# A change to a kernel

A Trainium2 kernel in Tile. Each change is traced through the code before it is run; then its result is given, and at the end why.

## The inputs

From the reference program:

~~~python
D_MODEL = 1024
BATCH = 1
SEQ = 512
DEPTH = 2
GRID_W = 64
CTX_LEN = 256
HEAD_DIM = 64
BRANCH_WIDTH = D_MODEL // 2
FOURIER_GROUP_DIM = 64
FOURIER_GROUPS = BRANCH_WIDTH // FOURIER_GROUP_DIM
CONV_WIDTH = BRANCH_WIDTH
CONV_KERNEL = 31
GQA_Q_HEADS = BRANCH_WIDTH // HEAD_DIM
GQA_GROUP = 4
GQA_KV_HEADS = GQA_Q_HEADS // GQA_GROUP
DIFF_QK_DIM = HEAD_DIM
DIFF_V_DIM = 2 * HEAD_DIM
DIFF_HEADS = BRANCH_WIDTH // DIFF_V_DIM
N_BRANCH = 4
FFN_HIDDEN = -(-8 * D_MODEL // (3 * 256)) * 256
ROPE_BASE = 10000.0
AXIS_ROT_DIM = HEAD_DIM // 2
Q_BLOCK = 128
EPS = 1e-6
LN_EPS = 1e-5
_IN_SIZES = (BRANCH_WIDTH,
             2 * CONV_WIDTH,
             GQA_Q_HEADS * HEAD_DIM,
             GQA_KV_HEADS * HEAD_DIM,
             GQA_KV_HEADS * HEAD_DIM,
             DIFF_HEADS * 2 * DIFF_QK_DIM,
             DIFF_HEADS * 2 * DIFF_QK_DIM,
             DIFF_HEADS * DIFF_V_DIM,
             N_BRANCH * D_MODEL)
IN_COLS = sum(_IN_SIZES)
~~~

The reference program's inputs, by name, type and shape:

~~~text
x: float32 [1, 512, 1024]
c: float32 [1, 1024]
ctx: float32 [1, 256, 1024]
c_ctx: float32 [1024]
w_ada: float32 [2, 1024, 6144]
b_ada: float32 [2, 6144]
norm_mix: float32 [2, 1024]
w_in: float32 [2, 1024, 7936]
w_four: float32 [2, 512, 1024]
conv_w: float32 [2, 31, 512]
conv_b: float32 [2, 512]
conv_ln_g: float32 [2, 512]
conv_ln_b: float32 [2, 512]
w_conv: float32 [2, 512, 1024]
q_norm: float32 [2, 64]
k_norm: float32 [2, 64]
w_gqa: float32 [2, 512, 1024]
lam_q1: float32 [2, 64]
lam_k1: float32 [2, 64]
lam_q2: float32 [2, 64]
lam_k2: float32 [2, 64]
diff_norm: float32 [2, 128]
w_diff: float32 [2, 512, 1024]
w_out: float32 [2, 1024, 1024]
norm_ffn: float32 [2, 1024]
w_ffn1: float32 [2, 1024, 2816]
w_ffn3: float32 [2, 1024, 2816]
w_ffn2: float32 [2, 2816, 1024]
final_norm: float32 [1024]
~~~

## The kernel

This version passes the check below. Parts that the changes do not touch are left out, as marked.

~~~python
import math
from contextlib import ExitStack
import numpy as np
import concourse.bass as bass
import concourse.tile as tile
from concourse import mybir
from concourse.masks import make_identity
from concourse._compat import with_exitstack
F32 = mybir.dt.float32
F32R = mybir.dt.float32r
AF = mybir.ActivationFunctionType
ALU = mybir.AluOpType
AX = mybir.AxisListType
PSUM = bass.MemoryType.PSUM
DRAM = bass.MemoryType.DRAM
P = 128
D = 1024
NC_ = D // P
X = 512
CT = 256
NTOK = X + CT
DEPTH = 2
FF = 2816
NF = FF // P
KT = 31
EPS = 1e-6
LN_EPS = 1e-5
UB = X + KT - 1 + CT + KT - 1
AB = UB - (KT - 1)
CO = X + KT - 1
OFF_F, OFF_C, OFF_GQ, OFF_GK, OFF_GV, OFF_DQ, OFF_DK, OFF_DV, OFF_G = (
    0, 512, 1536, 2048, 2176, 2304, 2816, 3328, 3840)
def segs(lo, hi):
    out = []
    if lo < X:
        out.append((lo, min(hi, X), 0))
    if hi > X:
        out.append((max(lo, X), hi, 1))
    return out
@with_exitstack
def block_kernel(ctx: ExitStack, tc: tile.TileContext, x, c, ctx_in, c_ctx, w_ada, b_ada, norm_mix, w_in,
# ... lines 42 to 44 left out
    nc = tc.nc
    cp = ctx.enter_context(tc.tile_pool(name="cp", bufs=1))
    hp = ctx.enter_context(tc.tile_pool(name="hp", bufs=1))
    accp = ctx.enter_context(tc.tile_pool(name="accp", bufs=8))
    wp = ctx.enter_context(tc.tile_pool(name="wp", bufs=4))
    tp = ctx.enter_context(tc.tile_pool(name="tp", bufs=3))
    smp = ctx.enter_context(tc.tile_pool(name="smp", bufs=6))
    dp = ctx.enter_context(tc.tile_pool(name="dp", bufs=1, space=DRAM))
    def ttile(n=512, name="t"):
        t = tp.tile([P, 512], F32, tag="t", name=name)
        return t[:, :n]
    ident = cp.tile([P, P], F32, name="ident")
    make_identity(nc, ident)
    ones2 = cp.tile([P, 2], F32, name="ones2")
    nc.vector.memset(ones2, 1.0)
    half2 = cp.tile([P, 2], F32, name="half2")
    nc.vector.memset(half2, 0.0)
    nc.vector.memset(half2[0:64, 0:1], 1.0)
    nc.vector.memset(half2[64:128, 1:2], 1.0)
    mean1 = cp.tile([P, 1], F32, name="mean1")
    nc.vector.memset(mean1, 1.0 / 512)
    mhalf = cp.tile([P, 16], F32, name="mhalf")
    nc.vector.memset(mhalf, -0.5)
    cosT = cp.tile([P, X], F32, name="cosT")
    sinT = cp.tile([P, X], F32, name="sinT")
    cols = cp.tile([P, 4, P], F32, name="cols")
    sil = cp.tile([P, NC_, 32], F32, name="sil")
    neglam = cp.tile([P, DEPTH], F32, name="neglam")
    xd = dp.tile([NC_, P, NTOK], F32, name="xd")
    C_BADA, C_NM, C_NF = 0, 96, 112
    mods = {}
    def col(g, i):
        return cols[:, g, i:i + 1]
    psx = ctx.enter_context(ExitStack())
    def ada_steps(l, b, ptile, wtile):
        pa = ptile()
        for k in range(NC_):
            for j in range(4):
                w = wtile()
                c0 = b * 2048 + j * 512
                nc.sync.dma_start(w, w_ada[l, k * P:(k + 1) * P, c0:c0 + 512])
                nc.tensor.matmul(pa[32 * j:32 * j + 32, :512], lhsT=sil[:, k, :], rhs=w,
                                 start=(k == 0), stop=(k == NC_ - 1), tile_position=(0, 32 * j))
            yield
        row = ttile(name="adarow")
        nc.vector.tensor_copy(row, pa[:, :512])
        pt = ptile()
        for q in range(4):
            nc.tensor.transpose(pt[:, q * P:(q + 1) * P], row[:, q * P:(q + 1) * P], ident)
        if b == 0:
            mods[l] = cp.tile([P, 48, 2], F32, tag=f"mod{l}", name=f"mod{l}")
        m = mods[l]
        src = pt[:, :512].rearrange("p (q j r) -> p j q r", q=4, j=4, r=32)[:, :, :, 0:2]
# ... lines 98 to 101 left out
        def fold(o, cn):
            for r in range(2):
                nc.vector.tensor_scalar(m[:, o:o + 8, r], m[:, o:o + 8, r], 1.0, None, op0=ALU.add)
                nc.vector.tensor_mul(m[:, o:o + 8, r], m[:, o:o + 8, r], cols[:, 0, cn + 8 * l:cn + 8 * l + 8])
# ... lines 106 to 113 left out
    with ExitStack() as st:
        ip = st.enter_context(tc.tile_pool(name="ip", bufs=1, reuse_waits="tile"))
        ps = st.enter_context(tc.tile_pool(name="ips", bufs=8, space=PSUM, reuse_waits="tile"))
        rows = [ip.tile([P, P], F32, name=f"rows{g}") for g in range(4)]
# ... lines 118 to 134 left out
        xrow = ip.tile([P, 6, D], F32, name="xrow")
        nc.scalar.dma_start(xrow[:, 0:4], x.rearrange("o (t p) d -> p (o t) d", p=P))
        nc.scalar.dma_start(xrow[:, 4:6], ctx_in.rearrange("o (t p) d -> p (o t) d", p=P))
        for g in (3, 0, 1, 2):
            pc = ps.tile([P, 512], F32, tag="T", name="pc")
# ... lines 140 to 142 left out
        th = smp.tile([P, 16], F32, tag="sil", name="th")
# ... lines 144 to 152 left out
        for cch in range(NC_):
            xc = accp.tile([P, NTOK], F32, tag="acc", name="xT")
            for lo, hi in ((0, 384), (384, 768)):
                pt = ps.tile([P, 512], F32, tag="T", name="ptx")
# ... lines 157 to 160 left out
        for _ in ada_steps(0, 0, lambda: ps.tile([P, 512], F32, tag="T", name="pa"), lambda: ip.tile([P, 512], F32, tag="wada", name="wada", bufs=16)):
# ... lines 162 to 164 left out
        lamv = ip.tile([P, 4, DEPTH, 64], F32, name="lamv")
        for i, v in enumerate((lam_q1, lam_k1, lam_q2, lam_k2)):
            nc.scalar.dma_start(lamv[:, i], v.unsqueeze(0).to_broadcast([P, DEPTH, 64]))
        lq = ip.tile([P, 2, DEPTH, 64], F32, name="lq")
        ls = ip.tile([P, 2, DEPTH], F32, name="ls")
# ... lines 170 to 177 left out
    def rstd(stat, n, scale, eps, name="r"):
        v = smp.tile([P, 16], F32, tag="var", name="var")
        nc.vector.tensor_scalar(v[:, :n], stat, scale, eps, op0=ALU.mult, op1=ALU.add)
        r = smp.tile([P, 16], F32, tag="rst", name=name)
        nc.gpsimd.tensor_tensor(r[:, :n], v[:, :n], mhalf[:, :n], op=ALU.pow)
        return r
    def norm_range(bank, xs, h, mod, oA, oB, lo, hi):
        nt = (hi - lo) // P
        acc = ttile(hi - lo, "nacc")
# ... lines 187 to 193 left out
        pst = bank()
# ... lines 195 to 208 left out
    def wsplit(st, n):
        wh = wp.tile([P, 4, P], F32R, tag="wh", name="wh")
        nc.scalar.copy(wh[:, :n], st[:, :n])
        wl = wp.tile([P, 4, P], F32R, tag="wl", name="wl")
        lastv[0] = nc.vector.tensor_sub(wl[:, :n], st[:, :n], wh[:, :n]).ins
        return [(wh[:, i], wl[:, i]) for i in range(n)]
    def wload(W, r0, c0, nk):
        res = []
        for kb in range(0, nk, 4):
            n = min(4, nk - kb)
            s = wp.tile([P, 4, P], F32, tag="ws", name="ws", bufs=3)
            nc.sync.dma_start(s[:, :n], W[r0 + kb * P:r0 + (kb + n) * P, c0:c0 + P].rearrange("(c p) n -> p c n", p=P))
            res += wsplit(s, n)
        return res
    def mm3(o, ws, xh, xl):
        n = len(ws)
        for k in range(n):
            wh, wl = ws[k]
            nc.tensor.matmul(o, lhsT=wh, rhs=xh(k), start=(k == 0), stop=False)
            nc.tensor.matmul(o, lhsT=wh, rhs=xl(k), start=False, stop=False)
            nc.tensor.matmul(o, lhsT=wl, rhs=xh(k), start=False, stop=(k == n - 1))
    clk = [0.0]
    lastv = [None]
    def mm3g(o, ws, xh, xl):
        n = len(ws)
        cols_ = o.shape[-1]
        for k in range(n):
            wh, wl = ws[k]
            nc.tensor.matmul(o, lhsT=wh, rhs=xh(k), start=(k == 0), stop=False)
            nc.tensor.matmul(o, lhsT=wh, rhs=xl(k), start=False, stop=False)
            nc.tensor.matmul(o, lhsT=wl, rhs=xh(k), start=False, stop=(k == n - 1))
            if k % 2 == 1:
                clk[0] += 6 * cols_ / 2400.0
                yield 6 * cols_ / 2400.0
    def drain(g):
        for _ in g:
            pass
    for l in range(DEPTH):
        last = l == DEPTH - 1
        NT = X if last else NTOK
# ... lines 249 to 253 left out
        with ExitStack() as st:
            sp = st.enter_context(tc.tile_pool(name="sp", bufs=8, reuse_waits="tile"))
            pp = st.enter_context(tc.tile_pool(name="pp", bufs=1, space=PSUM, reuse_waits="tile"))
            def stile(shape, dt=F32, name="s"):
                n = 1
                for d in shape:
                    n *= d
                t = sp.tile([P, 2 * NTOK], dt, tag="s", name=name)
                v = t[:, :n]
                if len(shape) == 2:
                    v = v.rearrange("p (a b) -> p a b", a=shape[0])
                if len(shape) == 3:
                    v = v.rearrange("p (a b c) -> p a b c", a=shape[0], b=shape[1])
                return v
            def etile(n=NTOK, name="e"):
                t = sp.tile([P, NTOK], F32, tag="e", name=name, bufs=3)
                return t[:, :n]
            def fbank():
                return pp.tile([P, 512], F32, tag="f", name="pf", bufs=2)
            def bank():
                return pp.tile([P, 512], F32, tag="T", name="pT", bufs=2)
            def sbank():
                return pp.tile([P, 2, NTOK], F32, tag="S", name="pS", bufs=1)
            h = hp.tile([P, 2, NC_, NTOK], F32R, tag="h", name="h")
# ... lines 278 to 281 left out
            def hh(lo, hi):
                return (lambda k: h[:, 0, k, lo:hi]), (lambda k: h[:, 1, k, lo:hi])
            def gt_tile(n):
                t = sp.tile([P, halves[0][1]], F32, tag="g", name="tg", bufs=2)
                return t[:, :n]
            def unit(ws, lo, hi):
                o = fbank()
                mm3(o[:, :hi - lo], ws, *hh(lo, hi))
                return o[:, :hi - lo]
            r52 = [(0, X)] if last else [(0, X), (X, NTOK)]
            NU = X + KT - 1 if last else UB
            NA = X if last else AB
            def utile(n, name):
                return sp.tile([P, NU], F32, tag="u", name=name, bufs=5)[:, :n]
# ... lines 296 to 299 left out
            NTAP = 5
# ... lines 301 to 303 left out
                def tap(t):
                    if t == 0:
                        box["a"] = utile(NA, "ca")
                        ca.append(box["a"])
                    a = box["a"]
                    u = ub[cch][:, t:t + NA]
                    w = cols[:, cw, 4 * t + cch:4 * t + cch + 1]
                    if t == 0:
                        nc.vector.tensor_scalar(a, u, w, col(3, 4 * l + cch), op0=ALU.mult, op1=ALU.add)
                    else:
                        nc.vector.scalar_tensor_tensor(a, u, w, a, op0=ALU.mult, op1=ALU.add)
                tapq.extend((lambda t=t: tap(t)) for t in range(KT))
            def run_taps(n):
                with tc.issue_after(lastv[0]):
                    for _ in range(min(n, len(tapq))):
                        tapq.pop(0)()
# ... lines 320 to 336 left out
            NR = 384 if not last else 256
            zs = stile([4, NR], name="zs")
            zd = stile([4, NR], name="zd")
            zm = smp.tile([P, 4, 2], F32, tag="zm", name="zm", bufs=1)
# ... lines 341 to 367 left out
            def gate_units(b, yh):
                res = []
                for n in range(NC_):
                    box = {}
                    for hi_, (lo, hi) in enumerate(halves):
                        def f(n=n, lo=lo, hi=hi, hi_=hi_, box=box):
                            if hi_ == 0:
                                box["g"] = wload(w_in[l], 0, OFF_G + b * D + n * P, NC_)
                                box["y"] = wload((w_four, w_conv, w_gqa, w_diff)[b][l], 0, n * P, 4)
                                if b == 0:
                                    macc.append(accp.tile([P, NTOK], F32, tag="acc", name="macc"))
                            pg = fbank()[:, :hi - lo]
                            yield from mm3g(pg, box["g"], *hh(lo, hi))
                            tg = gt_tile(hi - lo)
                            nc.scalar.activation(tg, pg, AF.Tanh, scale=0.5)
                            py = fbank()[:, :hi - lo]
                            yield from mm3g(py, box["y"], lambda k: yh[k][:, 0, lo:hi], lambda k: yh[k][:, 1, lo:hi])
                            m = macc[n][:, lo:hi]
                            if b == 0:
                                nc.vector.scalar_tensor_tensor(m, tg, 1.0, py, op0=ALU.add, op1=ALU.mult)
                            else:
                                nc.vector.scalar_tensor_tensor(tg, tg, 1.0, py, op0=ALU.add, op1=ALU.mult)
                                nc.vector.tensor_add(m, m, tg)
                        res.append(f)
                return res
            def rot_rope(src, o):
                rot = ttile(X, "rot")
                for bl in range(4):
                    nc.gpsimd.dma_start(rot[bl * 32:bl * 32 + 32], src[(bl ^ 1) * 32:(bl ^ 1) * 32 + 32, :X])
                nc.vector.tensor_mul(rot, rot, sinT)
                nc.vector.tensor_mul(src[:, :X], src[:, :X], cosT)
                nc.vector.tensor_add(o[:, :X], src[:, :X], rot)
            def split(src, n, name):
                y = stile([2, NTOK], F32R, name)
                nc.scalar.copy(y[:, 0, :n], src[:, :n])
                nc.vector.tensor_sub(y[:, 1, :n], src[:, :n], y[:, 0, :n])
                return y
            def split_q(e, n):
                y = stile([2, NTOK], F32R, "qhl")
                for a in range(2):
                    p0, p1 = slice(64 * a, 64 * a + 64), slice(64 - 64 * a, 128 - 64 * a)
                    nc.scalar.copy(y[p0, a, :n], e[p0, :n])
                    nc.vector.tensor_sub(y[p1, a, :n], e[p0, :n], y[p0, a, :n])
                return y
            def split_k(e):
                ys = [stile([2, NTOK], F32R, "khl") for _ in range(2)]
                for a in range(2):
                    p0, p1 = slice(64 * a, 64 * a + 64), slice(64 - 64 * a, 128 - 64 * a)
                    for p_ in (p0, p1):
                        nc.scalar.copy(ys[0][p_, a], e[p0])
                        nc.vector.tensor_sub(ys[1][p_, a], e[p0], ys[0][p0, a])
                return ys
            def qk_gqa(ws, hs, gcol, isq, res):
                n = hs[-1][1]
                e = sp.tile([P, NT], F32, tag="qe", name="qe", bufs=1) if isq else etile(name="ke")
                sqs = []
                for lo, hi in hs:
                    pu = fbank()[:, :hi - lo]
                    yield from mm3g(pu, ws, *hh(lo, hi))
                    sq = ttile(hi - lo, "sq")
                    nc.scalar.activation(sq, pu, AF.Square)
                    nc.scalar.activation(e[:, lo:hi], pu, AF.Copy, scale=gcol)
                    sqs.append((sq, lo, hi))
                rot_rope(e, e)
                yield None
                pst = bank()
                for sq, lo, hi in sqs:
                    for t in range(lo // P, hi // P):
# ... lines 436 to 439 left out
                if isq:
                    rq = smp.tile([P, 12], F32, tag="rq", name="rq", bufs=2)
# ... lines 442 to 453 left out
            def v_tok(ws, store):
                e = etile(name="vf")
                for lo, hi in kvh:
                    pu = fbank()[:, :hi - lo]
                    yield from mm3g(pu, ws, *hh(lo, hi))
                    nc.scalar.copy(e[:, lo:hi], pu)
                yield None
                for a, b in ((0, 4), (4, 6)):
                    pv = bank()
                    for t in range(a, b):
                        nc.tensor.transpose(pv[:, (t - a) * P:(t - a + 1) * P], e[:, t * P:(t + 1) * P], ident)
                    store(pv[:, :(b - a) * P], a, b)
            def scores(q, k, ks, t, ko, nk):
                S = sbank()
                for a in range(2):
                    cuts = [0, 512, NTOK] if a == 0 else [0, 256, NTOK]
                    for c0, c1 in zip(cuts, cuts[1:]):
                        c1 = min(c1, nk)
                        if c0 >= c1:
                            continue
                        for i in range(2):
                            clk[0] += (c1 - c0) / 2400.0
                            nc.tensor.matmul(S[:, a, c0:c1], lhsT=q[:, a, t * P:(t + 1) * P],
                                             rhs=k[i][:, ks[a], ko + c0:ko + c1], start=(i == 0), stop=(i == 1))
                return S
            def softmax_exp(S, nk, scale):
                nm = smp.tile([P, 2], F32, tag="nm", name="nm")
                ss = smp.tile([P, 2], F32, tag="ss", name="ss")
                nc.vector.reduce_max(nm, S[:, :, :nk], axis=AX.X, negate=True)
                if isinstance(scale, float):
                    nc.vector.tensor_scalar(nm, nm, scale, None, op0=ALU.mult)
                else:
                    nc.vector.tensor_mul(nm, nm, scale)
                es = []
                for a in range(2):
                    e = etile(nk, "e")
                    sc = scale if isinstance(scale, float) else scale[:, a:a + 1]
                    nc.scalar.activation(e, S[:, a, :nk], AF.Exp, bias=nm[:, a:a + 1], scale=sc, accum_out=ss[:, a:a + 1])
                    es.append(e)
                nc.vector.reciprocal(ss, ss)
                return es, ss
            def transp(e, pt, i, nkt):
                clk[0] += nkt * 0.107
                for a in range(0, nkt, 4):
                    b = min(nkt, a + 4)
                    pb = bank()
                    for t in range(a, b):
                        nc.tensor.transpose(pb[:, (t - a) * P:(t - a + 1) * P], e[:, t * P:(t + 1) * P], ident)
                    src = pb[:, :(b - a) * P].rearrange("p (t q) -> p t q", q=P)
                    nc.scalar.copy(pt[:, 0, a:b, i], src)
                    nc.vector.tensor_sub(pt[:, 1, a:b, i], src, pt[:, 0, a:b, i])
            def pttile():
                t = sp.tile([P, 2, 6, 2 * P], F32R, tag="pt", name="pt", bufs=1)
                return t, t.rearrange("p w k (i q) -> p w k i q", i=2)
            def krange(t):
                return (0, NTOK) if t < 4 else (X, CT)
            yc = []
            def conv_ln():
                chs = ca
                accs = [etile(name="cs")]
                rr = [(0, X, 0)] if last else [(0, X, 0), (X, NTOK, CO)]
                s = accs[0]
                for a, b, o in rr:
                    nc.vector.tensor_add(s[:, a:b], chs[0][:, o:o + b - a], chs[1][:, o:o + b - a])
                    for i in (2, 3):
                        nc.vector.tensor_add(s[:, a:b], s[:, a:b], chs[i][:, o:o + b - a])
                vs = etile(name="vs")
                yield None
                for a, b, o in rr:
                    pm = bank()
                    nc.tensor.matmul(pm[:, :b - a], lhsT=mean1.to_broadcast([P, P]), rhs=s[:, a:b], start=True, stop=True)
                    for i in range(4):
                        nc.vector.tensor_sub(chs[i][:, o:o + b - a], chs[i][:, o:o + b - a], pm[:, :b - a])
                        if i == 0:
                            nc.scalar.activation(vs[:, a:b], chs[i][:, o:o + b - a], AF.Square)
                        else:
                            q = ttile(b - a, "csq")
                            nc.scalar.activation(q, chs[i][:, o:o + b - a], AF.Square)
                            nc.vector.tensor_add(vs[:, a:b], vs[:, a:b], q)
                    yield None
                    pst = bank()
                    nt = (b - a) // P
                    for t in range(nt):
                        nc.tensor.matmul(pst[:, t:t + 1], lhsT=vs[:, a + t * P:a + (t + 1) * P], rhs=ones2[:, 0:1],
                                         start=True, stop=True)
                    r = rstd(pst[:, :nt], nt, 1.0 / 512, LN_EPS)
                    yield None
                    pr = bank()
                    for t in range(nt):
                        nc.tensor.transpose(pr[:, t * P:(t + 1) * P], r[:, t:t + 1].to_broadcast([P, P]), ident)
                    for i in range(4):
                        v = chs[i][:, o:o + b - a]
                        nc.vector.tensor_mul(v, v, pr[:, :b - a])
                for i in range(4):
                    for a, b, o in rr:
                        v = chs[i][:, o:o + b - a]
                        nc.scalar.activation(v, v, AF.Identity, scale=col(3, 8 + 4 * l + i), bias=col(3, 16 + 4 * l + i))
                        t = ttile(b - a, "ct")
                        nc.scalar.activation(t, v, AF.Tanh)
                        nc.vector.scalar_tensor_tensor(v, t, 1.0, v, op0=ALU.add, op1=ALU.mult)
            def conv_split():
                rr = [(0, X, 0)] if last else [(0, X, 0), (X, NTOK, CO)]
                for i in range(4):
                    y = stile([2, NTOK], F32R, "yc")
                    for a, b, o in rr:
                        v = ca[i][:, o:o + b - a]
                        nc.scalar.copy(y[:, 0, a:b], v)
                        nc.vector.tensor_sub(y[:, 1, a:b], v, y[:, 0, a:b])
                    yc.append(y)
            def ytile(name):
                return sp.tile([P, NT], F32, tag="y", name=name, bufs=4 if last else 2)
            def park(ys, name):
                if last:
                    return
                for i in range(2):
                    if i < len(ys) and not isinstance(ys[i], tuple):
                        d = dp.tile([P, NTOK], F32, name=f"{name}{i}")
                        nc.gpsimd.dma_start(d, ys[i])
                        ys[i] = (d,)
            def unpark(ys, name):
                res = [None] * 4
                for i in (2, 3, 0, 1):
                    y = ys[i]
                    if isinstance(y, tuple):
                        t = ytile(name)
                        nc.gpsimd.dma_start(t, y[0])
                        y = t
                    res[i] = split(y, NT, name)
                return res
            def proj_q(j, res):
                yield from qk_gqa(wload(w_in[l], 0, OFF_GQ + j * P, NC_), halves, col(3, 42 + l), True, res)
# ... lines 585 to 590 left out
            def store_vg(pv, a, b):
                src = pv.rearrange("p (t g d) -> p t g d", g=2, d=64)
                nc.scalar.copy(vg[:, a:b, :, 0:64], src)
                nc.vector.tensor_sub(vg[:, a:b, :, 64:128], src, vg[:, a:b, :, 0:64])
# ... lines 595 to 598 left out
            ust = sp.tile([P, 2, 3, X], F32, tag="pt", name="us", bufs=1)
            us = [ust[:, i] for i in range(2)]
            for kt, isd, so in nkt:
# ... lines 602 to 609 left out
                if mid:
                    gi = 1 if so else 0
                    pz = bank()
                    for cch in range(4):
                        nc.tensor.matmul(pz[0:1, cch * P:(cch + 1) * P], lhsT=zm[:, cch, gi:gi + 1], rhs=c64,
                                         start=True, stop=True)
                    nc.scalar.copy(us[kt // 3][0:1, kt % 3], pz[0:1])
            yhl = []
            for cch in range(4):
                y = stile([2, NTOK], F32R, "yf")
                po = bank()
                for kt in range(4):
                    nc.tensor.matmul(po, lhsT=us[kt // 3][:, kt % 3, cch * P:(cch + 1) * P], rhs=dft[kt // 2][:, kt % 2],
                                     start=(kt == 0), stop=(kt == 3))
                nc.scalar.copy(y[:, 0, 0:X], po)
                nc.vector.tensor_sub(y[:, 1, 0:X], po, y[:, 0, 0:X])
                if not last:
                    po = bank()
                    for kt in range(4, 6):
                        nc.tensor.matmul(po[:, :CT], lhsT=us[kt // 3][:, kt % 3, cch * P:(cch + 1) * P],
                                         rhs=dftb[:, 1 + kt - 4], start=(kt == 4), stop=(kt == 5))
                    nc.scalar.copy(y[:, 0, X:], po[:, :CT])
                    nc.vector.tensor_sub(y[:, 1, X:], po[:, :CT], y[:, 0, X:])
                yhl.append(y)
                run_taps(3)
            four_units = gate_units(0, yhl)
            kg = split_k(kgn[0])
            q0 = split_q(qs[0][0], NT)
            class Filler:
                def __init__(self, gens, cost, quanta):
                    self.g = list(gens)
                    self.rate = cost / quanta
                    self.b = 0.0
                    self.pend = []
                    self.side = []
                def pump(self):
                    for e in list(self.side):
                        if e[1] <= clk[0]:
                            try:
                                next(e[0])
                                e[1] = clk[0] + 2.5
                            except StopIteration:
                                self.side.remove(e)
                def park(self, g, gap=2.5):
                    self.side.append([g, clk[0] + gap])
                def done(self):
                    if self.pend:
                        self.g.insert(0, self.pend.pop(0))
                def chunk(self):
                    try:
                        c_ = next(self.g[0])
                    except StopIteration:
                        self.g.pop(0)
                        self.done()
                        return 0.0
                    if c_ is None:
                        self.park(self.g.pop(0))
                        self.done()
                        return 0.0
                    return c_
                def run(self, w):
                    self.b += self.rate * w
                    self.pump()
                    while self.g and self.b > 0.3:
                        self.b -= self.chunk()
                        self.pump()
                def flush(self):
                    while self.g:
                        self.chunk()
                        self.pump()
                    while self.side:
                        drain(self.side.pop(0)[0])
            def cost(nmm, rr):
                return sum(nmm * (hi - lo) / 2400.0 for lo, hi in rr)
            def pairup(us):
                k = len(halves)
                def both(i):
                    for f in us[i:i + k]:
                        yield from f()
                return [both(i) for i in range(0, len(us), k)]
            steps = [(j, t) for j in range(4) for t in range(nqt)]
            def wt(t):
                return 1.0 if t < 4 else 0.45
            def proj_dk(hd, box):
                ws = wload(w_in[l], 0, OFF_DK + hd * P, NC_)
                e = etile(name="kd")
                for lo, hi in kvh:
                    pu = fbank()[:, :hi - lo]
                    yield from mm3g(pu, ws, *hh(lo, hi))
                    nc.scalar.copy(e[:, lo:hi], pu)
                rot_rope(e, e)
                box["k"] = split_k(e)
            def proj_dq(hd, box):
                ws = wload(w_in[l], 0, OFF_DQ + hd * P, NC_)
                e = sp.tile([P, NT], F32, tag="qe", name="qe", bufs=1)
                for lo, hi in halves:
                    pu = fbank()[:, :hi - lo]
                    yield from mm3g(pu, ws, *hh(lo, hi))
                    nc.scalar.copy(e[:, lo:hi], pu)
                rot_rope(e, e)
                box["q"] = split_q(e, NT)
            def proj_dv(hd, box):
                def store_vd(pv, a, b):
                    if a == 0:
                        box["v"] = stile([2, 6, P], F32R, "vd")
                    v = box["v"]
                    src = pv.rearrange("p (t d) -> p t d", d=P)
                    nc.scalar.copy(v[:, 0, a:b], src)
                    nc.vector.tensor_sub(v[:, 1, a:b], src, v[:, 0, a:b])
                yield from v_tok(wload(w_in[l], 0, OFF_DV + hd * P, NC_), store_vd)
            def od_norm(o):
                sqs = []
                for lo, hi in halves:
                    sq = ttile(hi - lo, "osq")
                    nc.scalar.activation(sq, o[:, lo:hi], AF.Square)
                    sqs.append(sq)
                yield None
                rs = []
                for sq, (lo, hi) in zip(sqs, halves):
                    nt = (hi - lo) // P
                    pst = bank()
                    for t in range(nt):
                        nc.tensor.matmul(pst[:, t:t + 1], lhsT=sq[:, t * P:(t + 1) * P], rhs=ones2[:, 0:1],
                                         start=True, stop=True)
                    rs.append(rstd(pst[:, :nt], nt, 1.0 / P, EPS))
                yield None
                yield None
                for r, (lo, hi) in zip(rs, halves):
                    pr = bank()
                    for t in range((hi - lo) // P):
                        nc.tensor.transpose(pr[:, t * P:(t + 1) * P], r[:, t:t + 1].to_broadcast([P, P]), ident)
                    nc.vector.scalar_tensor_tensor(o[:, lo:hi], o[:, lo:hi], col(3, 40 + l),
                                                   pr[:, :hi - lo], op0=ALU.mult, op1=ALU.mult)
                    yield None
                hd = yd.index(o)
                if hd < 2:
                    park1(yd, hd, "ydd")
            def park1(ys, i, name):
                if last:
                    return
                d = dp.tile([P, NTOK], F32, name=f"{name}{i}")
                nc.gpsimd.dma_start(d, ys[i])
                ys[i] = (d,)
            yg, yd = [], []
            with tc.manual_schedule(engines={mybir.EngineType.PE}):
                fill = Filler([proj_q(1, qs[1])] + pairup(four_units), 8 * cost(36, halves) + 3 * cost(24, halves),
                              sum(wt(t) for _, t in steps) + 2.0)
                qcur = {0: (q0, qs[0][1])}
                box = {}
                def issue(i):
                    j, t = steps[i]
                    ko, nk = krange(t)
                    q, rq = qcur[j]
                    S = scores(q, kg, (j // 2, j // 2), t, ko, nk)
                    return softmax_exp(S, nk, rq[:, 2 * t:2 * t + 2])
                fill.run(1.4)
                nxt = issue(0)
                fill.run(0.6)
                for i, (j, t) in enumerate(steps):
                    run_taps(2)
                    if t == 0:
                        y = ytile("yg")
                        yg.append(y)
                    ko, nk = krange(t)
                    k0, nkt_ = ko // P, nk // P
                    es, ss = nxt
                    for a in range(2):
                        nc.vector.tensor_scalar(es[a], es[a], ss[:, a:a + 1], None, op0=ALU.mult)
                    if i + 1 < len(steps):
                        nxt = issue(i + 1)
                    else:
                        fill.flush()
                        drain(proj_dk(0, box))
                    if t % 2 == 0:
                        pvs = pp.tile([P, 512], F32, tag="pv", name="pv", bufs=1)
                    pt, pt5 = pttile()
                    for a in range(2):
                        transp(es[a], pt5, a, nkt_)
                        fill.run(wt(t) * (0.25 if a == 0 else 0.45))
                    if i + 1 == len(steps):
                        drain(proj_dq(0, box))
                    c0 = (t % 2) * 256
                    for w in range(2):
                        for kt in range(nkt_):
                            nc.tensor.matmul(pvs[:, c0:c0 + 256], lhsT=vg[:, k0 + kt, j // 2], rhs=pt[:, w, kt],
                                             start=(kt == 0 and w == 0), stop=(kt == nkt_ - 1 and w == 1))
                    if t % 2 == 1:
                        lo = (t - 1) * P
                        tb = ttile(512, "pvb")
                        nc.scalar.copy(tb[0:64], pvs[64:128])
                        for a in range(2):
                            sl = lambda z: z.rearrange("p (t a q) -> p a t q", t=2, a=2)[:, a]
                            nc.vector.tensor_add(y[64 * a:64 * a + 64, lo:lo + 256].rearrange("p (t q) -> p t q", t=2),
                                                 sl(tb[0:64]), sl(pvs[0:64]))
                    if t == nqt - 2 and j < 3:
                        assert len(qs[j + 1]) == 2, (j, t)
                        qcur[j + 1] = (split_q(qs[j + 1][0], NT), qs[j + 1][1])
                        if j < 2:
                            qs.append([])
                            fill.pend.append(proj_q(j + 2, qs[j + 2]))
                    clk[0] += nkt_ * 0.214
                    fill.run(wt(t) * 0.3)
                    if t == nqt - 1 and j < 2:
                        park1(yg, j, "ygd")
                run_taps(len(tapq))
                ygh = unpark(yg, "ygh")
                dv = proj_dv(0, box)
                for c_ in dv:
                    if c_ is None:
                        break
                gu = pairup(gate_units(2, ygh))
                per = sum(wt(t) for t in range(nqt - 1)) + 1.0
                fill = Filler(gu[:2], 2 * cost(36, halves), per)
                fill.park(conv_ln(), 0.0)
                drain(dv)
                def issue(i):
                    t = steps[i][1]
                    ko, nk = krange(t)
                    S = scores(box["q"], box["k"], (0, 1), t, ko, nk)
                    return softmax_exp(S, nk, 0.125)
                nxt = issue(0)
                fill.run(1.0)
                for i, (hd, t) in enumerate(steps):
                    if t == 0:
                        o = ytile("yd")
                        yd.append(o)
                        v = box["v"]
                    ko, nk = krange(t)
                    k0, nkt_ = ko // P, nk // P
                    es, ss = nxt
                    nc.vector.tensor_mul(ss[:, 1:2], ss[:, 1:2], neglam[:, l:l + 1])
                    nc.scalar.activation(es[1], es[1], AF.Copy, scale=ss[:, 1:2])
                    nc.vector.scalar_tensor_tensor(es[0], es[0], ss[:, 0:1], es[1], op0=ALU.mult, op1=ALU.add)
                    if t < nqt - 1:
                        nxt = issue(i + 1)
                        fill.run(wt(t) * 0.4)
                    elif hd < 3:
                        while fill.g:
                            fill.chunk()
                        drain(proj_dk(hd + 1, box))
                    if t % 2 == 0:
                        pt, pt5 = pttile()
                    transp(es[0], pt5, t % 2, nkt_)
                    if t < nqt - 1:
                        fill.run(wt(t) * 0.6)
                    elif hd < 3:
                        drain(proj_dq(hd + 1, box))
                        dv = proj_dv(hd + 1, box)
                        for c_ in dv:
                            if c_ is None:
                                break
                    if t % 4 == 0:
                        pvs = pp.tile([P, 512], F32, tag="pv", name="pv", bufs=1)
                    if t % 2 == 1:
                        c0 = (t % 4 - 1) * P
                        for i_, (vi, pi) in enumerate(((0, 0), (1, 0), (0, 1))):
                            for kt in range(nkt_):
                                nc.tensor.matmul(pvs[:, c0:c0 + 256], lhsT=v[:, vi, k0 + kt], rhs=pt[:, pi, kt],
                                                 start=(kt == 0 and i_ == 0), stop=(kt == nkt_ - 1 and i_ == 2))
                        clk[0] += nkt_ * 0.32
                    if t % 4 == 3 or t == nqt - 1:
                        lo = (t // 4) * 512
                        n = (t + 1) * P - lo
                        nc.scalar.copy(o[:, lo:lo + n], pvs[:, :n])
                    if t == nqt - 1:
                        fill.park(od_norm(o))
                        if hd < 3:
                            drain(dv)
                            nxt = issue(i + 1)
                            fill.g = gu[2 * hd + 2:2 * hd + 4]
                            fill.b = 0.0
                            fill.run(1.0)
                fill.flush()
            conv_split()
            ada = []
            if l == 0:
                ada = [ada_steps(0, b, lambda: sbank().rearrange("p a b -> p (a b)"), lambda: etile(512, "wada")) for b in (1, 2)]
            def dense(units):
                for f in units:
                    drain(f())
                    for _ in range(2):
                        if ada:
                            try:
                                next(ada[0])
                            except StopIteration:
                                ada.pop(0)
# ... lines 896 to 898 left out
        with ExitStack() as st:
            gp = st.enter_context(tc.tile_pool(name="gp", bufs=14, reuse_waits="tile"))
            pf = st.enter_context(tc.tile_pool(name="pf", bufs=1, space=PSUM, reuse_waits="tile"))
            def fbank():
                return pf.tile([P, 512], F32, tag="f", name="pf", bufs=5)
            def tbank():
                return pf.tile([P, 512], F32, tag="T", name="pT", bufs=2)
            mg = []
            xT = []
            oh = [(0, 256), (256, 512)] if last else [(0, X), (X, NTOK)]
            for n in range(NC_):
                mg.append(gp.tile([P, 2, NTOK], F32R, tag="g", name="mg"))
# ... lines 911 to 914 left out
            for n in range(NC_):
                xc = accp.tile([P, NTOK], F32, tag="acc", name="xT")
                nc.gpsimd.dma_start(xc[:, :NT], xd[n, :, :NT])
                xT.append(xc)
            def resid(pu, n, lo, hi, og):
                for a, b, rr in segs(lo, hi):
                    nc.vector.scalar_tensor_tensor(xT[n][:, a:b], pu[:, a - lo:b - lo], mod[:, og + n, rr:rr + 1],
                                                   xT[n][:, a:b], op0=ALU.mult, op1=ALU.add)
            h = hp.tile([P, 2, NC_, NTOK], F32R, tag="h", name="h")
# ... lines 924 to 931 left out
            if not last:
                ada = [ada_steps(l + 1, b, lambda: pf.tile([P, 512], F32, tag="ada", name="pa"),
                                 lambda: gp.tile([P, 512], F32, tag="wada", name="wada", bufs=4)) for b in range(3)]
            def ffn_up(f, g, rngs):
                w1 = wload(w_ffn1[l], 0, f * P, NC_)
                w3 = wload(w_ffn3[l], 0, f * P, NC_)
                for lo, hi in rngs:
                    p1 = fbank()[:, :hi - lo]
                    mm3(p1, w1, lambda k: h[:, 0, k, lo:hi], lambda k: h[:, 1, k, lo:hi])
                    t = gp.tile([P, 512], F32, tag="tf", name="tf", bufs=2)[:, :hi - lo]
# ... lines 942 to 948 left out
            for gi, grp_ in enumerate(groups):
                gt = []
                for f in grp_:
                    gt.append(gp.tile([P, 2, NTOK], F32R, tag="g", name="g"))
# ... lines 953 to 974 left out
            if last:
                gb = gp.tile([P, 2 * NTOK], F32, tag="g", name="gb")[:, :D]
                nc.gpsimd.dma_start(gb, final_norm.unsqueeze(0).to_broadcast([P, D]))
                for lo, hi in oh:
# ... lines 979 to 992 left out
                    for t in range(nt):
                        ot = gp.tile([P, 2 * NTOK], F32, tag="g", name="ot")
# ... lines 995 to 1002 left out
def _consts():
# ... lines 1004 to 1008 left out
    cs = np.cos(ang.astype(np.float64)).T
    sn = np.sin(ang.astype(np.float64)).T
    t_cos = np.tile(cs, (4, 1)).astype(np.float32)
    t_sin = np.concatenate([-sn, sn, -sn, sn], 0).astype(np.float32)
    def dft(L):
        n2 = L // 2
        k = np.arange(n2)[:, None]
        j = np.arange(L)[None, :]
        s = 1.0 / math.sqrt(L * 64)
        a = 2 * np.pi * ((k * j) % L) / L
        lo = -np.sin(a)
        lo[0] = 1.0 - 2.0 * (np.arange(L) % 2)
        return (np.concatenate([np.cos(a), lo], 0) * s).astype(np.float32)
# ... lines 1022 to 1026 left out
_INS = ['x', 'c', 'ctx', 'c_ctx', 'w_ada', 'b_ada', 'norm_mix', 'w_in', 'w_four', 'conv_w', 'conv_b', 'conv_ln_g',
        'conv_ln_b', 'w_conv', 'q_norm', 'k_norm', 'w_gqa', 'lam_q1', 'lam_k1', 'lam_q2', 'lam_k2', 'diff_norm',
        'w_diff', 'w_out', 'norm_ffn', 'w_ffn1', 'w_ffn3', 'w_ffn2', 'final_norm']
_CONSTS = ['t_cos', 't_sin', 't_dft', 't_dftc', 't_c64', 't_s64']
_OUTS = [((1, X, D), 'float32')]
def kernel(**inputs):
# ... lines 1033 to 1037 left out
    for name in _INS + _CONSTS:
        a = np.ascontiguousarray(consts[name] if name in consts else inputs[name])
        arrays[f"in_{name}_dram"] = a
        args.append(nc.dram_tensor(f"in_{name}_dram", a.shape, mybir.dt.from_np(a.dtype), kind="ExternalInput").ap())
    for i, (shape, dtype) in enumerate(_OUTS):
        args.append(nc.dram_tensor(f"out_{i}_dram", shape, mybir.dt.from_np(np.dtype(dtype)), kind="ExternalOutput").ap())
# ... lines 1044 to 1048 left out
~~~

## The check

Each version is built for the chip and then run in the instruction-level simulator with its race detector on. The run must end, and the outputs must be finite and agree with the reference within bounds. A version can fail by a data race, a semaphore race, a deadlock, NaN or inf, wrong values, a read of memory that it has not written, or a refusal by the build. The simulator fills memory that was never written with NaN and refuses most reads of bytes that still belong to an earlier tile. Tile gives a tile its slot at its first write; tiles of one tag take their slots in the order in which the code first writes them, while other ready work may be reordered; a deadlock over slots is found when the kernel is built.

## Change 1, to the kernel above

~~~diff
--- before.py
+++ after.py
@@ -48,7 +48,7 @@
     accp = ctx.enter_context(tc.tile_pool(name="accp", bufs=8))
     wp = ctx.enter_context(tc.tile_pool(name="wp", bufs=4))
     tp = ctx.enter_context(tc.tile_pool(name="tp", bufs=3))
-    smp = ctx.enter_context(tc.tile_pool(name="smp", bufs=6))
+    smp = ctx.enter_context(tc.tile_pool(name="smp", bufs=3))
     dp = ctx.enter_context(tc.tile_pool(name="dp", bufs=1, space=DRAM))
     def ttile(n=512, name="t"):
         t = tp.tile([P, 512], F32, tag="t", name=name)
@@ -393,7 +393,7 @@
             def rot_rope(src, o):
                 rot = ttile(X, "rot")
                 for bl in range(4):
-                    nc.gpsimd.dma_start(rot[bl * 32:bl * 32 + 32], src[(bl ^ 1) * 32:(bl ^ 1) * 32 + 32, :X])
+                    nc.scalar.dma_start(rot[bl * 32:bl * 32 + 32], src[(bl ^ 1) * 32:(bl ^ 1) * 32 + 32, :X])
                 nc.vector.tensor_mul(rot, rot, sinT)
                 nc.vector.tensor_mul(src[:, :X], src[:, :X], cosT)
                 nc.vector.tensor_add(o[:, :X], src[:, :X], rot)
@@ -490,7 +490,6 @@
                     sc = scale if isinstance(scale, float) else scale[:, a:a + 1]
                     nc.scalar.activation(e, S[:, a, :nk], AF.Exp, bias=nm[:, a:a + 1], scale=sc, accum_out=ss[:, a:a + 1])
                     es.append(e)
-                nc.vector.reciprocal(ss, ss)
                 return es, ss
             def transp(e, pt, i, nkt):
                 clk[0] += nkt * 0.107
@@ -518,7 +517,7 @@
                     for i in (2, 3):
                         nc.vector.tensor_add(s[:, a:b], s[:, a:b], chs[i][:, o:o + b - a])
                 vs = etile(name="vs")
-                yield None
+                yield 7.0
                 for a, b, o in rr:
                     pm = bank()
                     nc.tensor.matmul(pm[:, :b - a], lhsT=mean1.to_broadcast([P, P]), rhs=s[:, a:b], start=True, stop=True)
@@ -530,14 +529,14 @@
                             q = ttile(b - a, "csq")
                             nc.scalar.activation(q, chs[i][:, o:o + b - a], AF.Square)
                             nc.vector.tensor_add(vs[:, a:b], vs[:, a:b], q)
-                    yield None
+                    yield 7.0
                     pst = bank()
                     nt = (b - a) // P
                     for t in range(nt):
                         nc.tensor.matmul(pst[:, t:t + 1], lhsT=vs[:, a + t * P:a + (t + 1) * P], rhs=ones2[:, 0:1],
                                          start=True, stop=True)
                     r = rstd(pst[:, :nt], nt, 1.0 / 512, LN_EPS)
-                    yield None
+                    yield 7.0
                     pr = bank()
                     for t in range(nt):
                         nc.tensor.transpose(pr[:, t * P:(t + 1) * P], r[:, t:t + 1].to_broadcast([P, P]), ident)
@@ -646,8 +645,7 @@
                     for e in list(self.side):
                         if e[1] <= clk[0]:
                             try:
-                                next(e[0])
-                                e[1] = clk[0] + 2.5
+                                e[1] = clk[0] + (next(e[0]) or 2.5)
                             except StopIteration:
                                 self.side.remove(e)
                 def park(self, g, gap=2.5):
@@ -753,7 +751,7 @@
             yg, yd = [], []
             with tc.manual_schedule(engines={mybir.EngineType.PE}):
                 fill = Filler([proj_q(1, qs[1])] + pairup(four_units), 8 * cost(36, halves) + 3 * cost(24, halves),
-                              sum(wt(t) for _, t in steps) + 2.0)
+                              sum(wt(t) for _, t in steps) + 3.0)
                 qcur = {0: (q0, qs[0][1])}
                 box = {}
                 def issue(i):
@@ -762,21 +760,25 @@
                     q, rq = qcur[j]
                     S = scores(q, kg, (j // 2, j // 2), t, ko, nk)
                     return softmax_exp(S, nk, rq[:, 2 * t:2 * t + 2])
-                fill.run(1.4)
+                fill.run(2.2)
                 nxt = issue(0)
-                fill.run(0.6)
+                fill.run(0.8)
                 for i, (j, t) in enumerate(steps):
                     run_taps(2)
                     if t == 0:
+                        sbs = {}
                         y = ytile("yg")
                         yg.append(y)
                     ko, nk = krange(t)
                     k0, nkt_ = ko // P, nk // P
                     es, ss = nxt
-                    for a in range(2):
-                        nc.vector.tensor_scalar(es[a], es[a], ss[:, a:a + 1], None, op0=ALU.mult)
+                    nc.vector.reciprocal(ss, ss)
+                    sb = smp.tile([P, 2, 64], F32, tag="sb", name="sb", bufs=2)
+                    nc.gpsimd.tensor_copy(sb, ss.unsqueeze(2).to_broadcast([P, 2, 64]))
+                    sbs[t % 2] = sb
                     if i + 1 < len(steps):
                         nxt = issue(i + 1)
+                        fill.run(wt(t) * 0.25)
                     else:
                         fill.flush()
                         drain(proj_dk(0, box))
@@ -785,7 +787,7 @@
                     pt, pt5 = pttile()
                     for a in range(2):
                         transp(es[a], pt5, a, nkt_)
-                        fill.run(wt(t) * (0.25 if a == 0 else 0.45))
+                        fill.run(wt(t) * (0.2 if a == 0 else 0.3))
                     if i + 1 == len(steps):
                         drain(proj_dq(0, box))
                     c0 = (t % 2) * 256
@@ -797,10 +799,14 @@
                         lo = (t - 1) * P
                         tb = ttile(512, "pvb")
                         nc.scalar.copy(tb[0:64], pvs[64:128])
+                        pr = bank()
+                        for u_ in range(2):
+                            nc.tensor.transpose(pr[:, u_ * P:(u_ + 1) * P], sbs[u_].rearrange("p a d -> p (a d)"), ident)
                         for a in range(2):
                             sl = lambda z: z.rearrange("p (t a q) -> p a t q", t=2, a=2)[:, a]
                             nc.vector.tensor_add(y[64 * a:64 * a + 64, lo:lo + 256].rearrange("p (t q) -> p t q", t=2),
                                                  sl(tb[0:64]), sl(pvs[0:64]))
+                        nc.vector.tensor_mul(y[:, lo:lo + 256], y[:, lo:lo + 256], pr[:, :256])
                     if t == nqt - 2 and j < 3:
                         assert len(qs[j + 1]) == 2, (j, t)
                         qcur[j + 1] = (split_q(qs[j + 1][0], NT), qs[j + 1][1])
@@ -808,7 +814,7 @@
                             qs.append([])
                             fill.pend.append(proj_q(j + 2, qs[j + 2]))
                     clk[0] += nkt_ * 0.214
-                    fill.run(wt(t) * 0.3)
+                    fill.run(wt(t) * 0.25)
                     if t == nqt - 1 and j < 2:
                         park1(yg, j, "ygd")
                 run_taps(len(tapq))
@@ -834,12 +840,16 @@
                         o = ytile("yd")
                         yd.append(o)
                         v = box["v"]
+                        rss = []
                     ko, nk = krange(t)
                     k0, nkt_ = ko // P, nk // P
                     es, ss = nxt
-                    nc.vector.tensor_mul(ss[:, 1:2], ss[:, 1:2], neglam[:, l:l + 1])
-                    nc.scalar.activation(es[1], es[1], AF.Copy, scale=ss[:, 1:2])
-                    nc.vector.scalar_tensor_tensor(es[0], es[0], ss[:, 0:1], es[1], op0=ALU.mult, op1=ALU.add)
+                    rs = smp.tile([P, 2], F32, tag="rs", name="rs", bufs=5)
+                    nc.vector.reciprocal(rs, ss)
+                    nc.vector.scalar_tensor_tensor(ss[:, 1:2], rs[:, 1:2], neglam[:, l:l + 1], ss[:, 0:1],
+                                                   op0=ALU.mult, op1=ALU.mult)
+                    nc.vector.scalar_tensor_tensor(es[0], es[1], ss[:, 1:2], es[0], op0=ALU.mult, op1=ALU.add)
+                    rss.append(rs)
                     if t < nqt - 1:
                         nxt = issue(i + 1)
                         fill.run(wt(t) * 0.4)
@@ -870,7 +880,12 @@
                     if t % 4 == 3 or t == nqt - 1:
                         lo = (t // 4) * 512
                         n = (t + 1) * P - lo
+                        pr = bank()
+                        for u_ in range(n // P):
+                            nc.tensor.transpose(pr[:, u_ * P:(u_ + 1) * P],
+                                                rss[t // 4 * 4 + u_][:, 0:1].to_broadcast([P, P]), ident)
                         nc.scalar.copy(o[:, lo:lo + n], pvs[:, :n])
+                        nc.vector.tensor_mul(o[:, lo:lo + n], o[:, lo:lo + n], pr[:, :n])
                     if t == nqt - 1:
                         fill.park(od_norm(o))
                         if hd < 3:
~~~

### Trace

1. The diff, hunk by hunk.
   - `smp` default goes 6 → 3 (tags `sil`, `var`, `rst`, `nm`, `ss`).
   - `rot_rope`: DMAs move from gpsimd to scalar.
   - `softmax_exp`: reciprocal removed.
   - `conv_ln`: three `yield None` become `yield 7.0`; `pump` uses the yielded value as gap.
   - Filler quanta 3.0 and changed `run` weights.
   - GQA loop: new tag `sb` (bufs=2), a gpsimd broadcast copy, transposes into `bank()`, a multiply of `y`.
   - Diff loop: new tag `rs` (bufs=5), list `rss`, folded scaling, transposes and a multiply of `o`.

2. Is any tag of `smp` short at 3? `ss` and `nm` have a current and a next instance. `rst` has up to two held by `od_norm` and one by `conv_ln`, so 3. `var` is consumed by its own pow. No excess is seen here.

3. `rot_rope`: the skill says plain DMAs may issue from ACT, and they share the same engines. Tile still records source `src` and destination `rot`, so the following `tensor_mul(rot, rot, sinT)` waits. In `qk_gqa`, `rot_rope(e, e)` follows both halves' writes of `e`. Closed.

4. GQA normalisation. `nc.vector.reciprocal(ss, ss)` runs before the gpsimd copy to `sb[P,2,64]`; both are SBUF, legal for GpSimd. The transpose gives rows (a d) and columns q: row 64a+d holds 1/sum for head a, matching `y[64 * a:64 * a + 64, ...]`. At t=1 `sbs[0]`, `sbs[1]` cover 256 columns; at t=5 they hold steps 4 and 5. The multiply reads one PSUM input. `sb` of step 2 waits for the transposes at step 1, already earlier on PE. Unnormalised exps are at most 1 through the max bias. Closed.

5. Diff algebra: `ss[:,1] = rs1*neglam*ss0`, `es0 = e0 + e1*ss[:,1]`, and the output times rs0 gives e0/s0 + neglam*e1/s1. Correct. `rss`: t=3 reads indexes 0..3; t=5 has lo=512, n=256 and reads 4, 5. Five slots hold four live plus one. Closed.

6. Filler weights in the GQA loop: .25+.2+.3+.25 = 1.0 per full step, with 2.2+.8 before it, matching quanta 3.0. `proj_q(1)` is first in the list. No change of the assertion's meaning is seen.

7. `conv_ln` gap: what does it hold across yields? `accs = [etile(name="cs")]` and `vs = etile(name="vs")` are in tag `e` with `bufs=3`, the same tag as the two `etile(nk, "e")` of each softmax. In layer 0 `rr` has two ranges. `cs` is last read by the `pm` matmul of range (512,768), which runs in call 4 after the `pr` transposes of the first range. `vs` is first written in call 2 and last read in call 5. So from call 2 to call 4 two of the three `e` slots are held. How many softmax steps fall between?

8. Clock by hand, layer 0. `halves` is in a left-out line; `NR = 384` and cost 36·768/2400 = 11.52 suit two halves of 384, so a chunk is 0.96. `per` = 4+0.45+1 = 5.45; rate = 23.04/5.45 = 4.23. Take T=0 after `issue(0)`.
   - `fill.run(1.0)`: call 1 (`cs`), next due 7.0. Five chunks, T=4.8, b=-0.57.
   - i=0: `issue(1)` adds 1.28, T=6.08; run(.4): one chunk, T=7.04, so call 2 (`vs`), due 14.04. transp T=7.68; run(.6): three chunks, T=10.56.
   - i=1: `issue(2)` T=11.84; two chunks, T=13.76; transp T=14.40; call 3, due 21.40; two chunks T=16.32; pv adds 1.92, T=18.24.
   - i=2: `issue(3)` T=19.52; two chunks, T=21.44, so call 4.
   The PE order is thus: scores1, pm(0), transp0, scores2, transp1, pst(0), pv, scores3, pr, pm(1), transp2.

9. Slots of `e`, first writes in code order: es0[0], es0[1], cs, es1[0], es1[1], vs, es2[0], es2[1].
   - es0 and cs fill three. The combine of step 0 frees es0[1] for es1[0]; transp0 frees es0[0] for es1[1].
   - The combine of step 1 frees es1[1] for vs. Now cs, vs, es1[0] are live.
   - transp1 frees es1[0] for es2[0]. Live: cs, vs, es2[0].
   - es2[1] needs a slot. es2[0] is released only by transp2, which needs es2[1] through the combine. cs needs pm(1); vs needs call 5.

10. Can pm(1) run? It stands after scores3 on PE, and `manual_schedule(engines={...PE})` keeps that order; matmuls run in program order. scores3 writes `sbank()`, tag `S`, `bufs=1`, whose earlier tile is still to be read by the Exp that writes es2[1]. So es2[1] waits for cs, cs for pm(1), pm(1) for scores3, scores3 for the Exp of es2[1]. That is a cycle.

11. Does the same count accuse the old gap? With 2.5: call 2 at T=2.88, call 3 at 6.08, call 4 at about 8.64. That puts pm(1) after transp0 and before scores2. es1[1], the one blocked there, then receives cs's slot with no scores between, and scores2 waits for nothing later. The count therefore agrees with the passing code; only the gap of 7 puts two issues between `vs` and the release of `cs`.

12. How much does it hang on the assumed halves? Calls 2 and 4 are now at least 14 units apart, while a full step costs about 7, so two score issues fall between in any case close to this. The other places (`rs`, `sb`, `rst`, scaling) closed. Forecast: the slot cycle over tag `e` in layer 0's diff loop is met when the kernel is built, before any value is computed.

Verdict before the run: it deadlocks (chance of passing: 8 in 100).

### Result

The version deadlocked.

~~~text
DeadlockException: Deadlock detected!
Tile xT_9163 (needed by I-9164, InstDMACopy from kernel.py::932) is waiting for a slot of tag 'acc' of pool 'accp' (bufs=8); all of that tag's slots are held by macc_1952, macc_2144, macc_2390, macc_2828, macc_3095, macc_3535, macc_3815, macc_4053.
Tile e_4697 (needed by I-4698, InstActivation from kernel.py::491) is waiting for a slot of tag 'e' (without tag= or offset=, a tile's tag is its name) of pool 'sp' (bufs=3); all of that tag's slots are held by cs_4539, e_4695, vs_4546.
Tile wh_5019 (needed by I-5020, InstTensorCopy from kernel.py::211) is waiting for a slot of tag 'wh' (without tag= or offset=, a tile's tag is its name) of pool 'wp' (bufs=4); all of that tag's slots are held by wh_4745, wh_4751, wh_4757, wh_5013.
Tile ws_5177 (needed by I-5178, InstDMACopy from kernel.py::220) is waiting for a slot of tag 'ws' (without tag= or offset=, a tile's tag is its name) of pool 'wp' (bufs=3); all of that tag's slots are held by ws_5017, ws_5099, ws_5105.
Tile pS_4790 (needed by I-4791, InstMatmult from kernel.py::476) is waiting for a slot of tag 'S' of pool 'pp' (bufs=1); all of that tag's slots are held by pS_4682.
If the tiles on a line above must be live at the same time, raise bufs= for their tag or give some of them another tag.
  line 1059, in kernel: with tile.TileContext(nc, schedule_with_timeline_sim=True) as tc:
~~~

## Trying a fix

Steps 9 and 10 found it. In the message, e_4697 is es2[1], held out by cs_4539, vs_4546 and e_4695 (es2[0]); pS_4790 is scores3, behind pS_4682. Range (512, 768)'s mean matmul must free cs before the long waits.

~~~diff
--- before.py
+++ after.py
@@ -530,5 +530,6 @@
                             nc.scalar.activation(q, chs[i][:, o:o + b - a], AF.Square)
                             nc.vector.tensor_add(vs[:, a:b], vs[:, a:b], q)
-                    yield 7.0
+                yield 7.0
+                for a, b, o in rr:
                     pst = bank()
                     nt = (b - a) // P
~~~

Both mean matmuls now stand in call 2, before the first transposes, so cs is freed there and only vs is held across the gaps of 7. Two slots then serve each softmax pair. Arithmetic per range is unchanged. New risk: two mean banks fill tag T at once, but the first is freed by subtractions that need no e slot; six csq tiles share three t slots. A hidden fault elsewhere in the large change remains possible. Chance of passing: 84 in 100.

The patched version passed the check.

The run confirms that the deadlock is gone and the values agree; it was not run on a chip. The patch cures the fault for the check and keeps the 7.0 gaps. It gives up one yield in layer 0: `pst` of the second range shares a call with `pr` of the first. "only vs is held across the gaps of 7" is false: `cs` still spans the first gap. "must free cs before the long waits" fails likewise: call 2 follows that gap. The placement before the first transposes rests on step 8's guessed `halves`.

## Why change 1 failed

Rule: a slot is freed after its tile's last use, and `manual_schedule` keeps PE in code order; from the code and the message. A reader that frees a slot of `e` may therefore not stand on PE behind scores that wait for the Exp needing that slot. The first kernel had the same two tiles in tag `e`; its gap of 2.5 protected it.

On a chip. The build stops while the instructions are being ordered, so no program exists and nothing reaches a chip.

The trace in hindsight. Steps 7 to 10 decided it: the slot count, the clock and the PE order.

Recounted: 23.04/5.45 = 4.23, chunk 0.96, issue 1.28, calls 2, 3 and 4 at 7.04, 14.40 and 21.44; with the 2.5 gap 2.88, 6.08 and 8.64.

Step 8 guessed `halves` from `NR`. The ids agree with it, but new weights in step 1 do not by themselves single it out: a pair is 12 chunks, so the 13th, in step 1, loads new weights, and `wh_4745` lies between `pS_4682` and `pS_4790`. A pair costs 11.52 however the 768 columns are cut, so halves of 512 and 256 would also load new weights in step 1. The patched version shows that steps 2 to 6 hid no further fault that the check catches, since its patch leaves `smp`, `sb` and `rs` alone.

To carry over. When a change lengthens the delay between a generator's yields, list the tiles it holds across them and count their tag's slots against the tiles the main loop takes meanwhile. Then see whether the instruction that frees the held tile stands, on an engine kept in code order, behind one that waits for the blocked tile.
